# A change to a kernel

A Trainium2 kernel in raw Bass. Each change is traced through the code before it is run; then its result is given, and at the end why.

## The inputs

From the reference program:

~~~python
D_MODEL = 2048
BATCH = 1
SEQ = 256
DEPTH = 2
N_META = 16
N_A = DEPTH // 2
N_B = DEPTH - N_A
HG_KDIM = 128
HG_HEADS = D_MODEL // HG_KDIM
HG_FDIM = HG_HEADS * HG_KDIM
HG_VDIM = D_MODEL // HG_HEADS
CHUNK = 64
FOX_HEADS = 16
FOX_HDIM = D_MODEL // FOX_HEADS
Q_BLOCK = 128
EPS = 1e-6
MASK_VALUE = -1e30
DEPTH_2 = 1
HYENA_WIDTH = 1024
HYENA_ORDER = 2
HYENA_EMB = 33
HYENA_FILTER_HIDDEN = 64
HYENA_FAST_DECAY = 0.3
HYENA_SLOW_DECAY = 1.5
HYENA_TARGET = 1e-2
MLSTM_WIDTH = 1024
MLSTM_HEADS = 4
MLSTM_HEAD_DIM = MLSTM_WIDTH // MLSTM_HEADS
MLSTM_CHUNK = 128
N_MLSTM_GATES = 4 * MLSTM_HEADS
SHORT_CONV = 3
SHORT_CONV_CH = 3 * HYENA_WIDTH + 2 * MLSTM_WIDTH
IN_COLS = SHORT_CONV_CH + 2 * MLSTM_WIDTH + N_MLSTM_GATES + 2 * D_MODEL
FFN_HIDDEN = -(-8 * D_MODEL // (3 * 256)) * 256
RMS_EPS = 1e-6
_drawn_inputs = setup_inputs
def setup_inputs(seed=0):
    out = dict(first_inputs(seed))
    for name, value in second_inputs(seed + 1).items():
        if name != "x":
            out[name + "_2"] = value
    return out
def setup_inputs(seed=0):
    import zlib
    import numpy as np
    out = dict(_drawn_inputs(seed))
    spreads = {}
    factors = {'gamma_lb': 6.844,
     'a_norm': 3.129,
     'a_out_norm': 4.174,
     'kv_norm': 8.0,
     'fox_b_f': 4.451,
     'fox_k_norm': 8.0,
     'b_norm': 8.0,
     'b_q_norm': 8.0,
     'filt_freq1_2': 30.072,
     'filt_freq2_2': 30.968,
     'norm1_w_2': 8.0,
     'w_in_2': 3.483,
     'conv_w_2': 3.466,
     'conv_b_2': 64.0,
     'filt_w1_2': 3.624,
     'filt_b1_2': 4.386,
     'filt_w2_2': 3.616,
     'filt_b2_2': 8.0,
     'filt_w3_2': 3.584,
     'hyena_bias_2': 5.976,
     'mlstm_gate_bias_2': 64.0,
     'w_branch_a_2': 3.52,
     'w_branch_b_2': 64.0,
     'w_out_2': 3.473,
     'norm2_w_2': 64.0,
     'w_gate_up_2': 33.992,
     'w_down_2': 34.008}
    for name, (base, spread) in spreads.items():
        noise = np.random.default_rng([zlib.crc32(name.encode()), seed]).standard_normal(out[name].shape)
        drawn = base * np.exp(spread * noise) if base else spread * noise
        out[name] = jnp.asarray(drawn.astype(out[name].dtype))
    for name, factor in factors.items():
        out[name] = (out[name] * factor).astype(out[name].dtype)
    return out
~~~

## The kernel

This version passes the check below. Parts that the changes do not touch are left out, as marked.

~~~python
from contextlib import ExitStack
import numpy as np
import concourse.bass as bass
from concourse import mybir
F32 = mybir.dt.float32
F32R = mybir.dt.float32r
U32 = mybir.dt.uint32
ALU = mybir.AluOpType
ACT = mybir.ActivationFunctionType
X = mybir.AxisListType.X
P = 128
D = 2048
NT = D // P
META, SEQ = 16, 256
T = META + SEQ
HEADS = 16
HW = 1024
HT = HW // P
MH = 4
FFN = 5632
FT = FFN // P
FILT = 64
EMB = 33
# ... lines 24 to 28 left out
COLS = {}
# ... lines 30 to 34 left out
    COLS[_name] = _n
    _n += _w
NPARAM = _n
# ... lines 38 to 40 left out
ROUND = 1.5 * 2 ** 23
PI_BELOW = 3.1415925
# ... lines 43 to 46 left out
        self.c0, self.pairs, self.k_chunks = Product.chunks, pairs, k_chunks
# ... lines 48 to 62 left out
        self.c0, self.tok0, self.tokens = Product.chunks, tok0, tokens
# ... lines 64 to 68 left out
        self.c0, self.n_tiles, self.tok0, self.tokens = Product.chunks, n_tiles, tok0, tokens
# ... lines 70 to 74 left out
class HeadPlan:
# ... lines 76 to 95 left out
    def tiles_at(self, i, slot):
        before = self.prologue + sum(a + b for a, b in self.fills[:i])
        lower = 0 if i == 0 and slot == 0 else before if slot else before - self.fills[i - 1][1]
        upper = before + slot * self.fills[i][0]
# ... lines 100 to 122 left out
def program(nc, stream, h_in, params, consts, masks_a, mask_fox, mask_ml, dft, windows, z_pos, w1, w2, w3, out):
    prod = layout()
# ... lines 125 to 133 left out
    with ExitStack() as ctx:
        sems = {}
        def S(name):
            if name not in sems:
                sems[name] = ctx.enter_context(nc.semaphore(name))
            return sems[name]
        def sb(stack, name, shape, dt=F32):
            return stack.enter_context(nc.sbuf_tensor(name, shape, dt))
        raw = [sb(ctx, f"raw{i}", [P, CHUNK]) for i in range(RING)]
        hi = [sb(ctx, f"hi{i}", [P, CHUNK], F32R) for i in range(RING)]
        lo = [sb(ctx, f"lo{i}", [P, CHUNK], F32R) for i in range(RING)]
        H = sb(ctx, "H", [P, NT, T])
        par = sb(ctx, "par", [P, NPARAM])
        cst = sb(ctx, "cst", [P, 288])
# ... lines 148 to 154 stand in the diff
        def pc(name, i, rows=slice(0, P)):
            return par[rows, COLS[name] + i:COLS[name] + i + 1]
        def one_hot(i):
            return cst[:, 256 + 15 - i:256 + 31 - i]
        def pick(i, rows):
            return cst[0:rows, i:i + 1].to_broadcast([rows, P])
        with ExitStack() as ph:
            m_VT = sb(ph, "m_VT", [P, 2, HW])
            m_NM = [sb(ph, f"m_NM{s}", [P, 2, SEQ]) for s in range(2)]
            m_W = [sb(ph, f"m_W{s}", [P, 2, SEQ]) for s in range(2)]
            m_P = [sb(ph, f"m_P{s}", [P, 2, SEQ]) for s in range(2)]
# ... lines 166 to 173 stand in the diff
            f_xg = sb(ph, "f_xg", [P, NT, SEQ])
            f_sq = sb(ph, "f_sq", [P, NT, SEQ])
        XH = sb(ctx, "XH", [P, NT, T], F32R)
        XL = sb(ctx, "XL", [P, NT, T], F32R)
        with ExitStack() as ph:
            AQ = sb(ph, "AQ", [P, NT, T])
# ... lines 180 to 187 left out
            AB = sb(ph, "AB", [P, NT, T])
# ... lines 189 to 191 left out
        with ExitStack() as ph:
# ... lines 193 to 203 left out
            with ExitStack() as sub:
                BN = sb(sub, "BN", [P, NT, T])
            with ExitStack() as sub:
                b_R = sb(sub, "b_R", [P, 2, T + SEQ], F32R)
                b_rms = sb(sub, "b_rms", [HEADS, 2, T + SEQ])
                with ExitStack() as early:
# ... lines 210 to 217 stand in the diff
        with ExitStack() as ph:
# ... lines 219 to 235 stand in the diff
            GH = sb(ph, "GH", [P, FT, SEQ], F32R)
# ... lines 237 to 244 left out
        for name in ("a_in", "a_out", "kv", "b_in", "b_out", "w2", "out2", "gate_up"):
            prod[name].x_ready = piece0[name]
        prod["br_b"].x_ready = piece0["branches"]
        prod["br_a"].x_ready = piece0["branches"] + 2
# ... lines 249 to 255 stand in the diff
        def group_done(eng, q, p, gg):
# ... lines 257 to 259 left out
        def follow(eng, q, chunk, before, parts, mid=lambda: None, at=2, early={}):
# ... lines 261 to 304 left out
        def _(gp):
            gp.dma_start(a_m[:, :, :], masks_a).then_inc(S("masks_a_landed"), 16)
            def fold_squares(i, scratch, n):
                for half in range(2):
                    gp.wait_ge(S("squares"), 4 * i + 2 * half + 2)
# ... lines 310 to 312 left out
                gp.wait_ge(S("squares_adding"), 3 * (i - 1) + 2)
                t = scratch[:, 0:4, 0:n]
                gp.tensor_tensor(t, t, scratch[:, 8:12, 0:n], ALU.add).then_inc(S("squares_adding"), 1)
                gp.wait_ge(S("squares_adding"), 3 * (i - 1) + 3)
                t = scratch[:, 0:2, 0:n]
                gp.tensor_tensor(t, t, scratch[:, 2:4, 0:n], ALU.add).then_inc(S("squares_folded"), 1)
            for h in range(HEADS):
                gp.wait_ge(S("a_exp"), 4 * (h + 1))
                w = a_W[h % 2]
                gp.tensor_tensor(w[:, 2, :], AF[:, h, :], w[:, 2, :], ALU.mult).then_inc(S("a_state_in"), 1)
                gp.tensor_tensor(AB[:, h, :], AQ[:, h, :], AB[:, h, :], ALU.mult).then_inc(S("a_state_in"), 1)
            fold_squares(1, AB, T)
            gp.wait_ge(S("xl_ready"), x_split["kv"])
# ... lines 326 to 346 stand in the diff
            n_self = [0]
            def own(ins, name=None, count=None):
                if name is None:
                    n_self[0] += 1
                name, count = name or "act_own", count or n_self[0]
                ins.then_inc(S(name), 1)
                act.wait_ge(S(name), count)
            def chunk(q, p, gg, c):
# ... lines 355 to 357 left out
                act.activation(hi[s][:, :], raw[s][:, :], ACT.Copy).then_inc(hi_ready, 1)
            def prep(k):
                act.wait_ge(landed[k % RING], 16 * (k // RING + 1))
                act.wait_ge(chunk_used, k + 1)
                act.activation(hi[k % RING][:, :], raw[k % RING][:, :], ACT.Copy).then_inc(hi_ready, 1)
# ... lines 363 to 376 left out
            def scaled_input(name, i, scratch, tok0, n):
                act.wait_ge(chunk_used, prod[name].c0 + RING)
# ... lines 379 to 386 left out
            def rms(i, n):
                act.wait_ge(S("sum_ready"), i + 1)
                act.activation(small[:, 0, 0:n], PS[:, sum_bank[i], 0:n], ACT.Sqrt, bias=eps_t[:, :], scale=1.0 / D)\
# ... lines 390 to 396 stand in the diff
                    act.wait_ge(S("xg_ready"), 4 * k + 4)
                    act.activation(XH[:, 4 * k:4 * k + 4, :], AB[:, 4 * k:4 * k + 4, :], ACT.Copy).then_inc(S("xh_ready"), 1)
# ... lines 399 to 499 left out
            follow(act, prod["a_out"], chunk, lambda: None, [(2, nothing)],
                   early={3: a_last, 4: a_rest, 5: a_end, 6: lambda: a_split(3)})
# ... lines 502 to 587 left out
            follow(act, prod["b_out"], chunk, lambda: None, [(2, nothing)],
                   early={3: b_last, 4: lambda: b_split(2), 6: lambda: b_split(3)})
            q = prod["w2"]
            def silu_qk(p, gg):
                act.wait_ge(S("conv_step"), p * 24 + (12 * gg + 12))
                dst = QK[:, bass.ds((p - 3) * 8 + 4 * gg, 4), :]
# ... lines 594 to 598 left out
            def mixers():
# ... lines 600 to 615 left out
                act.activation(m_C[:, :], PS[:, 2, 0:16], ACT.Copy).then_inc(S("m_c"), 1)
                act.wait_ge(S("m_c"), 1)
                for n in range(2 * MH + 1):
# ... lines 619 to 627 left out
                    if n >= 1:
                        h, d = (n - 1) // 2, (n - 1) % 2
                        act.wait_ge(S("m_num"), n)
# ... lines 631 to 655 stand in the diff
                act.wait_ge(S("mixed"), k + 1)
                act.wait_ge(chunk_used, prod["br_a" if k < 2 else "out2"].c0 + RING)
                act.activation(XH[:, 4 * k:4 * k + 4, 0:SEQ], MG[:, 4 * k:4 * k + 4, :], ACT.Copy)\
# ... lines 659 to 668 left out
            def gate_up(p, gg):
# ... lines 670 to 683 left out
        def _(dve):
            n_self = [0]
            def own(ins, name=None, count=None):
                if name is None:
                    n_self[0] += 1
                name, count = name or "dve_own", count or n_self[0]
                ins.then_inc(S(name), 1)
                dve.wait_ge(S(name), count)
            def own_last(ins):
                n_self[0] += 1
                ins.then_inc(S("dve_own"), 1)
            def own_wait():
                dve.wait_ge(S("dve_own"), n_self[0])
# ... lines 697 to 724 left out
            def residual(q, gain, scratch, tok0, n):
                def after(p, gg):
                    group_done(dve, q, p, gg)
                    dst = H[:, p * 8 + 4 * gg:p * 8 + 4 * gg + 4, T - q.tokens:T]
# ... lines 729 to 733 left out
            def scaled_input(name, gain, scratch, tok0, n, missing):
                for k in range(4 - missing, 3):
                    gained(k, gain, scratch, tok0, n)
                dve.wait_ge(chunk_used, prod[name].c0 + RING)
# ... lines 738 to 741 left out
            def lo_piece(name, k, src, n):
                dve.wait_ge(S("xh_ready"), piece0[name] + k + 1)
                dve.tensor_tensor(XL[:, 4 * k:4 * k + 4, 0:n], src, XH[:, 4 * k:4 * k + 4, 0:n].bitcast(F32),
                                  ALU.subtract).then_inc(S("xl_ready"), 1)
            def rms(i, n):
                dve.wait_ge(S("rms_ready"), i + 1)
                own(dve.reciprocal(small[:, 1, 0:n], small[:, 0, 0:n]))
            def split(name, src, n):
                for k in range(4):
                    lo_piece(name, k, src(k), n)
# ... lines 752 to 769 stand in the diff
                    dve.wait_ge(S(f"h_landed{k}"), 16)
                    gained(k, "a_norm", AB, 0, T)
                    lo_piece("a_in", k, AB[:, 4 * k:4 * k + 4, :], T)
# ... lines 773 to 783 left out
            def a_first_sums():
# ... lines 785 to 787 left out
                dve.tensor_tensor(gam[:, 1, :], g0, gam[:, 0, :], ALU.subtract).then_inc(S("gam_diff"), 1)
# ... lines 789 to 851 left out
            def a_states(h):
# ... lines 853 to 859 left out
                for c in range(1, 4):
                    ins = dve.scalar_tensor_tensor(out=ss[:, c, :], in0=ss[:, c - 1, :], scalar=dec[:, h, c:c + 1],
# ... lines 862 to 1020 left out
            def b_clear_late():
                for s in range(2):
                    own_last(dve.memset(b_VT[s][:, 256:384], 0.0))
                own_wait()
                dve.sem_inc(S("b_cleared"), 1)
# ... lines 1026 to 1030 left out
            for k in range(2 * HEADS):
# ... lines 1032 to 1034 left out
                    b_clear()
                if k == 2:
# ... lines 1037 to 1042 stand in the diff
                    b_key_norm(k - HEADS - 2)
                prep(q.c0 + k + 4)
# ... lines 1045 to 1047 left out
            dve.wait_ge(S("f_t"), 1)
# ... lines 1049 to 1079 left out
            tail_b = follow(dve, prod["b_out"], chunk, lambda: None,
                            [(2, residual(prod["b_out"], "norm1", MG, META, SEQ))],
                            early={3: b_last, 4: b_rest, 6: lambda: b_split(3)})
            q = prod["w2"]
            def conv(dst_tiles, tile0):
                rest = MG[:, 2 * NT - GROUP:2 * NT, :]
                def after(p, gg):
# ... lines 1087 to 1091 left out
                    def dst(j, a, b):
                        return dst_tiles[:, bass.ds(p * 8 + (4 * gg + j - tile0), 1), a:b].rearrange("p o t -> p (o t)")
                    def src(j, a, b):
# ... lines 1095 to 1120 left out
            def mlstm():
# ... lines 1122 to 1161 left out
                dve.wait_ge(S("m_num"), 2 * MH)
# ... lines 1163 to 1168 left out
                dve.wait_ge(S("m_nume"), 2 * MH)
                for h in range(MH):
# ... lines 1171 to 1175 left out
                    own_wait()
                    own(dve.tensor_tensor(fw, fw, bw, ALU.add))
                    y = MO[:, 2 * h:2 * h + 2, :]
                    if h == 0:
# ... lines 1180 to 1243 stand in the diff
                for k in (2, 3):
                    lo_piece("branches", k, HY[:, 4 * (k - 2):4 * (k - 2) + 4, :], SEQ)
            def branch(q, second):
                def after(p, gg):
# ... lines 1248 to 1250 left out
                    if second:
                        dve.tensor_tensor(a, a, bank_group(gg, SEQ), ALU.mult).then_inc(bank_free[gg], 1)
                        dve.wait_ge(bank_free[gg], p + (q.use0[gg] + 2))
                        dve.tensor_tensor(a, a, b, ALU.add).then_inc(S("mixed"), 1)
# ... lines 1255 to 1260 left out
            def mixed_piece(k):
                dve.wait_ge(chunk_used, prod["br_a" if k < 2 else "out2"].c0 + RING)
                lo_piece("out2", k, MG[:, 4 * k:4 * k + 4, :], SEQ)
            tail_b = follow(dve, prod["br_b"], chunk, mixers, [(2, branch(prod["br_b"], False))], at=3,
                            early={2: tail_w2})
# ... lines 1266 to 1276 left out
            def gate_up(p, gg):
# ... lines 1278 to 1298 left out
        def _(pe):
# ... lines 1300 to 1303 left out
            def product(q, xh=XH, xl=XL, between={}, pieces=None):
                def pair(p, first):
                    for gg in range(2):
                        pe.wait_ge(bank_free[gg], p + (q.use0[gg] + 1))
                        for c in range(q.k_chunks):
                            s = q.slot(gg, c)
                            pe.wait_ge(lo_ready, q.index(p, gg, c) + (RING + 1))
                            for kk in range(2):
                                k = 2 * c + kk
                                x = q.x_tile + k
                                if first and gg == 0 and k % pieces[2] == 0:
                                    pe.wait_ge(S(pieces[0]), pieces[1] + k // pieces[2] + 1)
                                for j in range(GROUP):
                                    col = slice(512 * kk + 128 * j, 512 * kk + 128 * j + 128)
                                    ins = passes(4 * gg + j, q.tokens, hi[s][:, col], lo[s][:, col],
                                                 xh[:, x, 0:q.tokens], xl[:, x, 0:q.tokens],
                                                 k == 0, k == 2 * q.k_chunks - 1)
                            ins.then_inc(chunk_used, 1)
                            if first and gg == 0 and c in between:
                                between[c]()
                if pieces is None:
                    pieces = ("xl_ready", q.x_ready, 4)
                pair(0, True)
                with pe.Fori(1, q.pairs) as p:
                    pair(p, False)
# ... lines 1329 to 1339 left out
            def columns(q, chunk, bank, col0, kks=range(8), pieces=None):
                tile, c = chunk // 2, chunk % 2
                k0 = q.c0 + chunk
# ... lines 1343 to 1345 left out
                for kk in kks:
# ... lines 1347 to 1350 left out
                    dst = PS[:, bank, col0:col0 + q.tokens]
# ... lines 1352 to 1363 left out
            def squares_sum(i, scratch, n):
                if i < 4:
                    pe.wait_ge(bank_free[1], sums_after[i].use0[1] + 1)
                else:
                    pe.wait_ge(bank_free[0], sums_after[i].use0[0] + 3)
                tiles_left = 2 if i < 4 else NT
                for k in range(tiles_left):
                    if i < 4 and k == 0:
                        pe.wait_ge(S("squares_folded"), i)
                    elif i == 4 and k % 4 == 0:
                        pe.wait_ge(S("squares"), 4 * i + k // 4 + 1)
# ... lines 1375 to 1393 stand in the diff
                if blk == 0:
                    return t[:, 256:384]
                r = slice(0, 128) if rows is None else rows
# ... lines 1397 to 1417 left out
            def a_states(h):
# ... lines 1419 to 1423 left out
                lower, upper = slice(0, 64), slice(64, 128)
# ... lines 1425 to 1431 left out
            def a_outputs(h):
# ... lines 1433 to 1437 left out
                for blk, (a, b, _) in enumerate(blocks):
                    ins = pe.matmul(PS[:, 7, a:b], a_rows(vt, blk), am[:, a:b], start=True, stop=blk == 0)
                    if blk:
                        for half in range(2):
                            c = 2 * (blk - 1) + half
                            cols = slice(a + 64 * half, a + 64 * half + 64)
# ... lines 1444 to 1473 left out
            def a_next_last():
                a_norms(HEADS - 2)
# ... lines 1476 to 1482 stand in the diff
                return ident_r[:, h:h + 1].to_broadcast([P, P])
# ... lines 1484 to 1588 left out
            ins.then_inc(S("f_t"), 1)
# ... lines 1590 to 1599 left out
                    b_outputs(i - 1)
# ... lines 1601 to 1607 stand in the diff
            for b in range(4):
                for k in range(4):
                    t = 4 * (b % 2) + k
                    ins = pe.transpose(PS[:, 4 + b, 128 * k:128 * k + 128], MV[:, t, 128 * (b // 2):128 * (b // 2) + 128], ident)
# ... lines 1612 to 1634 left out
            def m_spread(n):
# ... lines 1636 to 1638 left out
                pe.matmul(PS[:, 2 + n % 2, 0:SEQ], pick(h, MH), MR[:, d, 5, :], start=True, stop=True).then_inc(S("m_spread"), 1)
            m_spread(0)
            m_spread(1)
            for n in range(2 * MH):
# ... lines 1643 to 1654 left out
                for k in range(2):
                    for st in range(2):
                        v = 2 * P * h + P * k
# ... lines 1658 to 1719 stand in the diff
                    ins = pe.matmul(PS[:, h, SEQ * d:SEQ * d + SEQ], pick(h, MH), MR[:, d, 2, :], start=True, stop=True)
# ... lines 1721 to 1741 stand in the diff
    k, n = w.shape
    return w.reshape(k // 256, 2, P, n // 512, 512).transpose(3, 0, 2, 1, 4).reshape(-1, P, CHUNK)
# ... lines 1744 to 1750 left out
def constants():
# ... lines 1752 to 1766 left out
    fox[:, 144:416] = np.where(np.arange(272)[None] <= META + 128 + qi, 0, MASKED)
    ml = np.zeros((P, 2, 2, SEQ), f)
    for st in range(2):
        src = 128 * st + np.arange(P)[:, None]
# ... lines 1771 to 1788 stand in the diff
    w_in = v["w_in_2"][0]
# ... lines 1790 to 1793 left out
    stream = np.concatenate([
# ... lines 1795 to 1799 left out
    h_in = np.concatenate([v["meta"], v["x"][0]]).T.reshape(NT, P, T).transpose(1, 0, 2)
    par = np.zeros((P, NPARAM), np.float32)
# ... lines 1802 to 1804 left out
    for name, key in (("a_norm", "a_norm"), ("a_out_norm", "a_out_norm"), ("kv_norm", "kv_norm"), ("k_norm", "fox_k_norm"),
                      ("b_norm", "b_norm"), ("q_norm", "b_q_norm"), ("norm1", "norm1_w_2"), ("norm2", "norm2_w_2"),
                      ("norm_f", "norm_f_w_2"), ("hyena_bias", "hyena_bias_2"), ("conv_b", "conv_b_2"),
                      ("conv_w", "conv_w_2")):
# ... lines 1809 to 1819 stand in the diff
    import concourse.bacc as bacc
    from concourse.bass_utils import run_bass_kernel_spmd
    nc = bacc.Bacc("TRN2", target_bir_lowering=False, num_devices=1)
    arrays = lay_out({k: np.asarray(a) for k, a in inputs.items()})
# ... lines 1824 to 1829 left out
~~~

## The check

Each version is built for the chip and then run in the instruction-level simulator with its race detector on. The run must end, and the outputs must be finite and agree with the reference within bounds. A version can fail by a data race, a semaphore race, a deadlock, NaN or inf, wrong values, a read of memory that it has not written, or a refusal by the build. The simulator fills memory that was never written with NaN and refuses most reads of bytes that still belong to an earlier tile.

## Change 1, to the kernel above

~~~diff
--- before.py
+++ after.py
@@ -148,7 +148,7 @@
         small = sb(ctx, "small", [P, 2, T])
         eps_t = sb(ctx, "eps_t", [P, 1])
         ident_r = sb(ctx, "ident_r", [P, HEADS], F32R)
-        h2T = sb(ctx, "h2T", [FILT, SEQ])
+        h2T = sb(ctx, "h2T", [P, 2, SEQ])
         ident = cst[:, 0:128]
         ones = cst[:, 128:256]
         PS = ctx.enter_context(nc.psum_tensor("PS", [P, 8, 512], F32))
@@ -166,8 +166,7 @@
             MR = sb(ph, "MR", [MH, 2, 6, SEQ])
         with ExitStack() as ph:
             y_win = sb(ph, "y_win", [P, 2, 2, 512])
-            y_FB = sb(ph, "y_FB", [P, 2, 2, 512])
-            y_SUM = sb(ph, "y_SUM", [P, 2, 512])
+            y_F = sb(ph, "y_F", [P, 2, 2, 512])
             y_K = sb(ph, "y_K", [P, 2, 2, 512])
             y_U = sb(ph, "y_U", [P, 2, 512])
         with ExitStack() as ph:
@@ -210,8 +209,8 @@
                     b_KS = [sb(early, f"b_KS{s}", [P, T]) for s in range(2)]
                     b_QS = [sb(early, f"b_QS{s}", [P, 2, SEQ]) for s in range(2)]
                     zp = sb(early, "zp", [EMB, SEQ])
-                    f_w = sb(early, "f_w", [FILT, 2, FILT])
-                    f_t = sb(early, "f_t", [FILT, 2, SEQ])
+                    f_w = sb(early, "f_w", [FILT, FILT + P])
+                    f_t = sb(early, "f_t", [P, 2, SEQ])
                 with ExitStack() as late:
                     b_VT = [sb(late, f"b_VT{s}", [P, 384]) for s in range(2)]
                     b_L = [sb(late, f"b_L{s}", [P, 416]) for s in range(2)]
@@ -219,17 +218,17 @@
             MG = sb(ph, "MG", [P, 2 * NT, SEQ])
             HY = sb(ph, "HY", [P, 3 * HT, SEQ])
             MO = sb(ph, "MO", [P, HT, SEQ])
+            dftm = sb(ph, "dftm", [P, 4, 2, P])
             with ExitStack() as sub:
                 MV = sb(sub, "MV", [P, HT, SEQ])
                 QK = sb(sub, "QK", [P, 2 * HT, SEQ])
                 ml_m = sb(sub, "ml_m", [P, 2, 2, SEQ])
-                dftm = sb(sub, "dftm", [P, 4, 2, SEQ])
                 m_C = sb(sub, "m_C", [P, 16])
             with ExitStack() as sub:
-                w3_0 = sb(sub, "w3_0", [FILT, 4, 512])
-                y_T = [sb(sub, f"y_T{s}", [P, 2, 512]) for s in range(2)]
-                w3_1 = sb(sub, "w3_1", [FILT, 4, 512])
-            w3_t = (w3_0, w3_1)
+                y_w3 = sb(sub, "y_w3", [P, 2, HW])
+                y_V = sb(sub, "y_V", [P, 2, 2, 512])
+                y_T = sb(sub, "y_T", [P, 2, 2, 512])
+                y_Z = sb(sub, "y_Z", [P, 2, 2, 512])
         with ExitStack() as ph:
             with ExitStack() as sub:
                 g_scratch = sb(sub, "g_scratch", [P, NT, SEQ])
@@ -249,7 +248,7 @@
         prod["b_in"].full_rms = True
         sums_after = [prod["a_in"], prod["kv"], prod["w2"], prod["gate_up"], prod["down"]]
         sum_bank = (7, 7, 7, 7, 3)
-        y_back_bank = (0, 0, 0, 4)
+        y_banks = {"input": 0, "sum": 2, "difference": 4, "filter": 4, "output": 6}
         landed = [S(f"chunk_landed{s}") for s in range(RING)]
         hi_ready, lo_ready, chunk_used = S("hi_ready"), S("lo_ready"), S("chunk_used")
         bank_free = [S("bank_free0"), S("bank_free1")]
@@ -326,21 +325,16 @@
             gp.dma_start(fox_m[:, :], mask_fox).then_inc(S("mask_fox_landed"), 16)
             gp.wait_ge(S("xl_ready"), x_split["b_in"])
             gp.dma_start(zp[:, :], z_pos).then_inc(S("mlp_landed"), 16)
-            gp.dma_start(f_w[0:EMB, 0, :], w1).then_inc(S("mlp_landed"), 16)
-            gp.dma_start(f_w[:, 1, :], w2).then_inc(S("mlp_landed"), 16)
+            gp.dma_start(f_w[0:EMB, 0:FILT], w1).then_inc(S("mlp_landed"), 16)
+            gp.dma_start(f_w[:, FILT:FILT + P], w2).then_inc(S("mlp_landed"), 16)
             gp.wait_ge(S("xl_ready"), x_split["w2"])
             gp.dma_start(ml_m[:, :, :, :], mask_ml).then_inc(S("mask_ml_landed"), 16)
             gp.dma_start(dftm[:, :, :, :], dft).then_inc(S("dft_landed"), 16)
             fold_squares(2, MG, SEQ)
-            w3_halves = w3.rearrange("p (b h n) -> h p b n", h=2, n=512)
             gp.wait_ge(S("m_vt"), 4)
-            gp.dma_start(w3_0[:, :, :], w3_halves[0]).then_inc(S("w3_landed0"), 16)
+            gp.dma_start(y_w3[:, :, :], w3).then_inc(S("w3_landed"), 16)
             gp.wait_ge(S("m_num"), 2 * MH)
-            gp.dma_start(y_win[:, :, :, :], windows[:, :, :, 0:512]).then_inc(S("window_landed0"), 16)
-            gp.wait_ge(S("m_out"), MH)
-            gp.dma_start(w3_1[:, :, :], w3_halves[1]).then_inc(S("w3_landed1"), 16)
-            gp.wait_ge(S("y_windowed"), 4 * 2)
-            gp.dma_start(y_win[:, :, :, :], windows[:, :, :, 512:1024]).then_inc(S("window_landed1"), 16)
+            gp.dma_start(y_win[:, :, :, :], windows).then_inc(S("window_landed"), 16)
             fold_squares(3, g_scratch, SEQ)
         @block.scalar
         def _(act):
@@ -390,7 +384,8 @@
                     .then_inc(S("rms_ready"), 1)
             def filter_sine(layer):
                 act.wait_ge(S("f_arg"), layer + 1)
-                act.activation(h2T[:, :] if layer else f_t[:, 1, :], f_t[:, 0, :], ACT.Sin)\
+                rows = slice(0, P if layer else FILT)
+                act.activation(h2T[:, 0, :] if layer else f_t[rows, 1, :], f_t[rows, 0, :], ACT.Sin)\
                     .then_inc(S("f_sin"), 1)
             def a_piece(k):
                 def do():
@@ -631,25 +626,35 @@
                         act.activation(QK[:, 8 * d + 2 * h:8 * d + 2 * h + 2, :],
                                        PS[:, 4 + d, :].rearrange("p (a t) -> p a t", a=2), ACT.Copy)\
                             .then_inc(S("m_nume"), 1)
-                def turned(u):
-                    act.wait_ge(S("y_ut"), u + 1)
-                    act.activation(y_U[:, :, :], PS[:, 2:4, :], ACT.Copy).then_inc(S("y_u"), 1)
-                def spectrum(u):
-                    for part in range(2):
-                        act.wait_ge(S("y_spec"), 2 * u + part + 1)
-                        if u and part == 0:
-                            act.wait_ge(S("y_prod"), u)
-                        act.activation(y_K[:, part, :, :], PS[:, 4 + 2 * part:6 + 2 * part, :], ACT.Copy)\
-                            .then_inc(S("y_k"), 1)
+                def turned(v):
+                    act.wait_ge(S("y_ut"), v + 1)
+                    if v:
+                        act.wait_ge(S("y_us"), v)
+                    act.activation(y_U[:, :, :], PS[:, 0:2, :], ACT.Copy).then_inc(S("y_u"), 1)
+                def first_half(name, dst, bank, v):
+                    act.wait_ge(S(f"y_{name}A"), v + 1)
+                    if v:
+                        act.wait_ge(S("y_prod"), v)
+                    act.activation(dst[:, :, 1, :], PS[:, bank:bank + 2, :], ACT.Copy).then_inc(S(f"y_{name}a"), 1)
+                def low_half(name, dst, bank, v):
+                    act.wait_ge(S(f"y_{name}s"), v + 1)
+                    act.activation(dst[:, :, 0, :], PS[:, bank:bank + 2, :], ACT.Copy).then_inc(S(f"y_{name}l"), 1)
                 turned(0)
-                spectrum(0)
-                for u in range(1, 4):
-                    spectrum(u)
-                    turned(u)
+                first_half("k", y_K, y_banks["filter"], 0)
+                first_half("u", y_V, y_banks["input"], 0)
+                low_half("k", y_K, y_banks["filter"], 0)
+                for v in range(4):
+                    low_half("u", y_V, y_banks["input"], v)
+                    if v < 3:
+                        turned(v + 1)
+                        first_half("k", y_K, y_banks["filter"], v + 1)
+                        first_half("u", y_V, y_banks["input"], v + 1)
+                        low_half("k", y_K, y_banks["filter"], v + 1)
+                act.wait_ge(S("y_prod"), 4)
                 for k in range(4):
                     src = (MO if k < 2 else HY)[:, 4 * (k % 2):4 * (k % 2) + 4, :]
-                    if k == 2:
-                        act.wait_ge(S("y_out"), 4)
+                    if k >= 2:
+                        act.wait_ge(S("y_out"), k + 1)
                     act.activation(XH[:, 4 * k:4 * k + 4, 0:SEQ], src, ACT.Copy).then_inc(S("xh_ready"), 1)
             follow(act, prod["br_b"], chunk, mixers, [(2, nothing)], at=3, early={2: tail_w2})
             def mixed_piece(k):
@@ -752,18 +757,25 @@
             dve.sem_inc(lo_ready, RING)
             dve.memset(eps_t[:, :], EPS).then_inc(S("eps_set"), 1)
             dve.wait_ge(S("params_landed"), 16)
-            rows = slice(0, FILT)
             def filter_argument(layer):
                 dve.wait_ge(S("f_mm"), layer + 1)
-                own(dve.tensor_scalar(f_t[:, 0, :], PS[rows, 4, 0:SEQ], pc(f"filt_b{layer + 1}", 0, rows),
+                rows = slice(0, P if layer else FILT)
+                arg, turns = f_t[rows, 0, :], f_t[rows, 1, :]
+                own(dve.tensor_scalar(arg, PS[rows, 4, 0:SEQ], pc(f"filt_b{layer + 1}", 0, rows),
                                       pc(f"filt_f{layer + 1}", 0, rows), ALU.add, ALU.mult))
-                own(dve.tensor_scalar(f_t[:, 1, :], f_t[:, 0, :], 1 / (2 * np.pi), ROUND, ALU.mult, ALU.add))
-                own(dve.tensor_scalar(f_t[:, 1, :], f_t[:, 1, :], -ROUND, None, ALU.add))
+                own(dve.tensor_scalar(turns, arg, 1 / (2 * np.pi), ROUND, ALU.mult, ALU.add))
+                own(dve.tensor_scalar(turns, turns, -ROUND, None, ALU.add))
                 for part in (TWO_PI_A, TWO_PI_B, TWO_PI_C):
-                    own(dve.scalar_tensor_tensor(out=f_t[:, 0, :], in0=f_t[:, 1, :], scalar=-part, in1=f_t[:, 0, :],
-                                                 op0=ALU.mult, op1=ALU.add))
-                dve.tensor_scalar(f_t[:, 0, :], f_t[:, 0, :], PI_BELOW, -PI_BELOW, ALU.min, ALU.max)\
-                    .then_inc(S("f_arg"), 1)
+                    own(dve.scalar_tensor_tensor(out=arg, in0=turns, scalar=-part, in1=arg, op0=ALU.mult, op1=ALU.add))
+                dve.tensor_scalar(arg, arg, PI_BELOW, -PI_BELOW, ALU.min, ALU.max).then_inc(S("f_arg"), 1)
+            def filter_rows():
+                dve.wait_ge(S("f_sin"), 2)
+                upper = slice(FILT, P)
+                own(dve.memset(h2T[upper, 0, 0:1], 0.0))
+                own_last(dve.tensor_copy(h2T[0:FILT, 1, :], h2T[0:FILT, 0, :]))
+                own_last(dve.tensor_scalar(h2T[upper, 1, :], h2T[upper, 0, :], -1.0, None, ALU.mult))
+                own_wait()
+                dve.sem_inc(S("h2_ready"), 1)
             q = prod["a_in"]
             def a_piece(k):
                 def do():
@@ -1037,6 +1049,8 @@
                     b_mid()
                 if k in (8, 14):
                     filter_argument(k // 14)
+                if k == HEADS:
+                    filter_rows()
                 if k == HEADS + 1:
                     b_inverse(1, 0, T)
                 if k >= HEADS + 2:
@@ -1180,64 +1194,62 @@
                         dve.wait_ge(S("m_o"), 2)
                     dve.tensor_tensor(y, y, fw, ALU.mult).then_inc(S("m_out"), 1)
             def hyena():
-                def windowed(u):
-                    if u % 2 == 0:
-                        dve.wait_ge(S(f"window_landed{u // 2}"), 16)
-                    for b in range(4):
-                        dve.wait_ge(S("y_filt"), 4 * u + b + 1)
-                        if u and b == 0:
-                            dve.wait_ge(S("y_spec"), 2 * u)
-                        dve.tensor_tensor(y_FB[:, b // 2, b % 2, :], PS[:, 4 + b, :], y_win[:, b // 2, b % 2, :],
-                                          ALU.mult).then_inc(S("y_windowed"), 1)
-                    dve.wait_ge(S("y_windowed"), 4 * (u + 1))
-                    own(dve.tensor_tensor(y_SUM[:, :, :], y_FB[:, 0, :, :], y_FB[:, 1, :, :], ALU.add),
-                        "y_sums", 2 * u + 1)
-                    dve.tensor_tensor(y_FB[:, 0, :, :], y_FB[:, 0, :, :], y_FB[:, 1, :, :], ALU.subtract)\
-                        .then_inc(S("y_sums"), 1)
-                def spectra_product(u):
-                    dve.wait_ge(S("y_uspec"), u + 1)
-                    dve.wait_ge(S("y_k"), 2 * u + 2)
-                    if u:
-                        dve.wait_ge(S("y_inv"), u)
-                    n_parts = 2 if u == 3 else 1
-                    for part in range(n_parts):
-                        w = 512 // n_parts
-                        cols = slice(w * part, w * part + w)
-                        uc, us = PS[:, 2:4, cols], PS[:, 0:2, cols]
-                        t0, t1 = (y_T[i][:, :, cols] for i in range(2))
-                        k0, k1 = (y_K[:, i, :, cols] for i in range(2))
-                        own_last(dve.tensor_tensor(t0, uc, k0, ALU.mult))
-                        own_last(dve.tensor_tensor(t1, us, k1, ALU.mult))
-                        own_wait()
-                        own(dve.tensor_tensor(t0, t0, t1, ALU.subtract), "y_spectrum", 2 * (u + part) + 1)
-                        own_last(dve.tensor_tensor(t1, uc, k1, ALU.mult))
-                        own_last(dve.tensor_tensor(k0, us, k0, ALU.mult))
-                        own_wait()
-                        own(dve.tensor_tensor(t1, t1, k0, ALU.add), "y_spectrum", 2 * (u + part) + 2)
-                    dve.sem_inc(S("y_prod"), 1)
-                def gated(u):
-                    half, o = u // 2, u % 2
-                    dve.wait_ge(S("y_inv"), u + 1)
+                def windowed(v):
+                    if v == 0:
+                        dve.wait_ge(S("window_landed"), 16)
+                    else:
+                        dve.wait_ge(S("y_ks"), v)
+                    for part, bank in enumerate((y_banks["sum"], y_banks["difference"])):
+                        dve.wait_ge(S("y_filt"), 4 * v + 2 * part + 2)
+                        dve.tensor_tensor(y_F[:, part, :, :], PS[:, bank:bank + 2, :], y_win[:, v % 2, :, :], ALU.mult)\
+                            .then_inc(S("y_windowed"), 1)
+                def high_half(name, dst, bank, v):
+                    dve.wait_ge(S(f"y_{name}a"), v + 1)
+                    dve.wait_ge(S(f"y_{name}s"), v + 1)
+                    own(dve.scalar_tensor_tensor(out=dst[:, :, 1, :], in0=dst[:, :, 1, :], scalar=2.0,
+                                                 in1=PS[:, bank:bank + 2, :], op0=ALU.mult, op1=ALU.subtract),
+                        f"y_{name}h", v + 1)
+                def spectra_product(v):
+                    dve.wait_ge(S("y_kl"), v + 1)
+                    dve.wait_ge(S("y_ul"), v + 1)
+                    uc, us, kc, ks, t0, t1 = (t[:, i] for t in (y_V, y_K, y_T) for i in range(2))
+                    own_last(dve.tensor_tensor(t0, uc, kc, ALU.mult))
+                    own_last(dve.tensor_tensor(t1, us, ks, ALU.mult))
+                    own_wait()
+                    own_last(dve.tensor_tensor(t0, t0, t1, ALU.subtract))
+                    own_last(dve.tensor_tensor(kc, us, kc, ALU.mult))
+                    own_wait()
+                    own(dve.tensor_tensor(t1, uc, ks, ALU.mult))
+                    own(dve.tensor_tensor(t1, t1, kc, ALU.add), "y_prod", v + 1)
+                    if v:
+                        dve.wait_ge(S("y_inv"), v)
+                    for part, op in enumerate((ALU.add, ALU.subtract)):
+                        dve.tensor_tensor(y_Z[:, :, part, :], y_T[:, :, 0, :], y_T[:, :, 1, :], op).then_inc(S("y_z"), 1)
+                def gated(v):
+                    half, o = v % 2, v // 2
+                    dve.wait_ge(S("y_inv"), v + 1)
                     for j in range(4):
                         t = 4 * half + j
                         own_last(dve.scalar_tensor_tensor(out=HY[:, t, :], in0=HY[:, t, :],
                                                           scalar=pc("hyena_bias", HT * o + t),
-                                                          in1=PS[:, y_back_bank[u] + j // 2,
+                                                          in1=PS[:, y_banks["output"] + j // 2,
                                                                  SEQ * (j % 2):SEQ * (j % 2) + SEQ],
                                                           op0=ALU.mult, op1=ALU.add))
                     own_wait()
                     y = HY[:, 4 * half:4 * half + 4, :]
                     own(dve.tensor_tensor(y, y, HY[:, HT * (o + 1) + 4 * half:HT * (o + 1) + 4 * half + 4, :],
-                                          ALU.mult), "y_out", u + 1)
+                                          ALU.mult), "y_out", v + 1)
                 windowed(0)
-                for u in range(4):
-                    if u < 3:
-                        windowed(u + 1)
-                    spectra_product(u)
-                    if u == 3:
+                for v in range(4):
+                    high_half("k", y_K, y_banks["filter"], v)
+                    high_half("u", y_V, y_banks["input"], v)
+                    spectra_product(v)
+                    if v < 3:
+                        windowed(v + 1)
+                    else:
                         for k in range(2):
                             lo_piece("branches", k, MO[:, 4 * k:4 * k + 4, :], SEQ)
-                    gated(u)
+                    gated(v)
             def mixers():
                 mlstm()
                 hyena()
@@ -1375,19 +1387,19 @@
                     ins = pe.matmul(PS[:, sum_bank[i], 0:n], ones, scratch[:, k, 0:n], start=k == 0,
                                     stop=k == tiles_left - 1)
                 ins.then_inc(S("sum_ready"), 1)
-                if i < 4:
-                    pe.wait_ge(S("rms_ready"), i + 1)
+            def root_read(i):
+                return lambda: pe.wait_ge(S("rms_ready"), i + 1)
             pe.sem_inc(chunk_used, RING)
             pe.sem_inc(bank_free[0], 1)
             pe.sem_inc(bank_free[1], 1)
             def filter_layer_1():
                 pe.wait_ge(S("mlp_landed"), 48)
                 pe.wait_ge(bank_free[1], prod["b_in"].use0[1] + 1)
-                pe.matmul(PS[0:FILT, 4, 0:SEQ], f_w[0:EMB, 0, :], zp[:, :], start=True, stop=True).then_inc(S("f_mm"), 1)
+                pe.matmul(PS[0:FILT, 4, 0:SEQ], f_w[0:EMB, 0:FILT], zp[:, :], start=True, stop=True).then_inc(S("f_mm"), 1)
             def filter_layer_2():
                 pe.wait_ge(S("f_sin"), 1)
                 pe.wait_ge(S("f_arg"), 1)
-                pe.matmul(PS[0:FILT, 4, 0:SEQ], f_w[:, 1, :], f_t[:, 1, :], start=True, stop=True).then_inc(S("f_mm"), 1)
+                pe.matmul(PS[:, 4, 0:SEQ], f_w[:, FILT:FILT + P], f_t[0:FILT, 1, :], start=True, stop=True).then_inc(S("f_mm"), 1)
             product(prod["a_in"], between={6: squares_sum_first, 7: lambda: pe.wait_ge(S("rms_ready"), 1)})
             blocks = ((0, 16, 0), (16, 144, 0), (144, 272, 128))
             def a_rows(t, blk, rows=None):
@@ -1476,7 +1488,7 @@
                 a_outputs(HEADS - 1)
             pe.wait_ge(S("a_zout"), HEADS)
             product(prod["a_out"], between={0: a_next_last, 1: lambda: a_norms(HEADS - 1)})
-            product(prod["kv"], between={5: lambda: squares_sum(1, AB, T)})
+            product(prod["kv"], between={5: lambda: squares_sum(1, AB, T), 7: root_read(1)})
             mini(prod["fl"])
             q = prod["b_in"]
             def pick_r(h):
@@ -1601,7 +1613,7 @@
             b_turn(HEADS - 1)
             pe.wait_ge(S("b_z"), HEADS // 2)
             product(prod["b_out"], between={1: lambda: b_outputs(HEADS - 1)})
-            product(prod["w2"], between={5: lambda: squares_sum(2, MG, SEQ)})
+            product(prod["w2"], between={5: lambda: squares_sum(2, MG, SEQ), 7: root_read(2)})
             mini(prod["gates"])
             for gg in range(2):
                 pe.wait_ge(bank_free[gg], prod["br_b"].use0[gg] + (1 if gg else 0))
@@ -1658,62 +1670,67 @@
                         ins = pe.matmul(PS[:, 4 + d, SEQ * k:SEQ * k + SEQ], m_VT[:, st, v:v + P], w[:, st, :],
                                         start=st == 0, stop=st == 1)
                 ins.then_inc(S("m_num"), 1)
-            cos_f, sin_f, cos_i, sin_i = range(4)
             pe.wait_ge(S("dft_landed"), 16)
-            def y_spectrum(bank, m, src):
-                for f in range(2):
+            def y_filters(v):
+                if v == 0:
+                    pe.wait_ge(S("w3_landed"), 16)
+                    pe.wait_ge(S("h2_ready"), 1)
+                else:
+                    pe.wait_ge(S("y_windowed"), 2 * v)
+                    pe.wait_ge(S("y_kl"), v)
+                    pe.wait_ge(S("y_kh"), v)
+                for part, bank in enumerate((y_banks["sum"], y_banks["difference"])):
                     for k in range(2):
-                        ins = pe.matmul(PS[:, bank + f, :], dftm[:, m, k, 128 * f:128 * f + 128], src[:, k, :],
-                                        start=k == 0, stop=k == 1)
+                        pe.matmul(PS[:, bank + k, :], h2T[:, part, k::2], y_w3[:, v // 2, 512 * (v % 2):512 * (v % 2) + 512],
+                                  start=True, stop=True).then_inc(S("y_filt"), 1)
+            def y_even(bank, src):
+                for m in range(2):
+                    ins = pe.matmul(PS[:, bank + m, :], dftm[:, m, 0, :], src[m][:, 0, :], start=True, stop=True)
                 return ins
-            def y_filters(u):
-                if u % 2 == 0:
-                    pe.wait_ge(S(f"w3_landed{u // 2}"), 16)
-                if u:
-                    pe.wait_ge(S("y_k"), 2 * u)
-                for b in range(4):
-                    pe.matmul(PS[:, 4 + b, :], h2T[:, 128 * (b % 2):128 * (b % 2) + 128],
-                              w3_t[u // 2][:, 2 * (u % 2) + b // 2, :], start=True, stop=True)\
-                        .then_inc(S("y_filt"), 1)
-            def y_filter_spectra(u):
-                pe.wait_ge(S("y_sums"), 2 * u + 1)
-                y_spectrum(4, cos_f, y_SUM).then_inc(S("y_spec"), 1)
-                pe.wait_ge(S("y_sums"), 2 * u + 2)
-                y_spectrum(6, sin_f, y_FB[:, 0]).then_inc(S("y_spec"), 1)
-            def y_turn(u):
-                if u:
-                    pe.wait_ge(S("y_prod"), u)
-                if u % 2:
-                    pe.wait_ge(S("y_out"), u)
+            def y_odd(bank, src):
+                for m in range(2):
+                    ins = pe.matmul(PS[:, bank + m, :], dftm[:, m, 1, :], src[m][:, 1, :], start=False, stop=True,
+                                    skip_group_check=True)
+                return ins
+            y_filter = (y_F[:, 0], y_F[:, 1])
+            y_input = (y_U, y_U)
+            def y_filter_even(v):
+                pe.wait_ge(S("y_windowed"), 2 * v + 2)
+                y_even(y_banks["filter"], y_filter).then_inc(S("y_kA"), 1)
+            def y_filter_odd(v):
+                pe.wait_ge(S("y_ka"), v + 1)
+                y_odd(y_banks["filter"], y_filter).then_inc(S("y_ks"), 1)
+            def y_turn(v):
+                if v:
+                    pe.wait_ge(S("y_ul"), v)
+                    pe.wait_ge(S("y_uh"), v)
+                if v >= 2:
+                    pe.wait_ge(S("y_out"), v - 1)
                 for k in range(2):
                     for j in range(4):
-                        ins = pe.transpose(PS[:, 2 + k, 128 * j:128 * j + 128],
-                                           HY[:, 4 * (u // 2) + j, 128 * k:128 * k + 128], ident)
+                        ins = pe.transpose(PS[:, y_banks["input"] + k, 128 * j:128 * j + 128],
+                                           HY[:, 4 * (v % 2) + j, k::2], ident)
                 ins.then_inc(S("y_ut"), 1)
-            def y_input_spectrum(u):
-                pe.wait_ge(S("y_u"), u + 1)
-                if u:
-                    pe.wait_ge(S("y_out"), u)
-                y_spectrum(2, cos_f, y_U)
-                y_spectrum(0, sin_f, y_U).then_inc(S("y_uspec"), 1)
-            def y_back(u):
-                pe.wait_ge(S("y_spectrum"), 2 * u + 2)
-                if u == 3:
-                    pe.wait_ge(S("y_k"), 2 * u + 2)
+            def y_input_even(v):
+                pe.wait_ge(S("y_u"), v + 1)
+                y_even(y_banks["input"], y_input).then_inc(S("y_uA"), 1)
+            def y_input_odd(v):
+                pe.wait_ge(S("y_ua"), v + 1)
+                y_odd(y_banks["input"], y_input).then_inc(S("y_us"), 1)
+            def y_back(v):
+                pe.wait_ge(S("y_z"), 2 * v + 2)
+                if v:
+                    pe.wait_ge(S("y_out"), v)
                 for j in range(4):
-                    if u == 3 and j == 2:
-                        pe.wait_ge(S("y_spectrum"), 2 * u + 4)
-                    n = 0
-                    for part, m in enumerate((cos_i, sin_i)):
-                        for f in range(2):
-                            ins = pe.matmul(PS[:, y_back_bank[u] + j // 2, SEQ * (j % 2):SEQ * (j % 2) + SEQ],
-                                            y_T[part][:, f, 128 * j:128 * j + 128], dftm[:, m, f, :],
-                                            start=n == 0, stop=n == 3)
-                            n += 1
+                    for k in range(2):
+                        c0 = SEQ * (j % 2) + k
+                        for m in range(2):
+                            ins = pe.matmul(PS[:, y_banks["output"] + j // 2, c0:c0 + SEQ - 1:2],
+                                            y_Z[:, m, k, 128 * j:128 * j + 128], dftm[:, 2 + m, k, :],
+                                            start=m == 0, stop=m == 1)
                 ins.then_inc(S("y_inv"), 1)
             pe.wait_ge(S("m_nume"), 2 * MH)
             pe.wait_ge(S("m_den"), 1)
-            y_filters(0)
             pe.wait_ge(S("m_rden"), 1)
             for h in range(MH):
                 for d in range(2):
@@ -1721,21 +1738,25 @@
                 ins.then_inc(S("m_rspread"), 1)
             pe.wait_ge(S("m_out"), MH)
             y_turn(0)
-            y_filter_spectra(0)
-            y_filters(1)
-            for u in range(4):
-                y_input_spectrum(u)
-                if u < 3:
-                    y_filter_spectra(u + 1)
-                y_back(u)
-                if u < 2:
-                    y_filters(u + 2)
-                if u < 3:
-                    y_turn(u + 1)
+            y_filters(0)
+            y_filter_even(0)
+            y_input_even(0)
+            y_filter_odd(0)
+            for v in range(4):
+                if v < 3:
+                    y_filters(v + 1)
+                y_input_odd(v)
+                if v < 3:
+                    y_turn(v + 1)
+                y_back(v)
+                if v < 3:
+                    y_filter_even(v + 1)
+                    y_input_even(v + 1)
+                    y_filter_odd(v + 1)
             product(prod["br_b"], between={3: lambda: pe.wait_ge(S("y_out"), 4)})
             product(prod["br_a"])
             product(prod["out2"])
-            product(prod["gate_up"], between={5: lambda: squares_sum(3, g_scratch, SEQ)})
+            product(prod["gate_up"], between={5: lambda: squares_sum(3, g_scratch, SEQ), 7: root_read(3)})
             product(prod["down"], GH, GL, pieces=("gl_ready", 0, 4))
             squares_sum(4, f_sq, SEQ)
 def tiles(w):
@@ -1771,18 +1792,16 @@
         tgt = np.arange(SEQ)[None]
         ml[:, 0, st] = np.where(src <= tgt, 0, MASKED)
         ml[:, 1, st] = np.where(src >= tgt, 0, MASKED)
-    ang = 2 * np.pi * (np.arange(SEQ)[None] + 0.5) * np.arange(SEQ)[:, None] / (2 * SEQ)
-    dft = np.stack([np.cos(ang), np.sin(ang), np.cos(ang).T / SEQ, np.sin(ang).T / SEQ])
-    dft = dft.reshape(4, 2, P, SEQ).transpose(2, 0, 1, 3).astype(f)
+    t = 2 * np.arange(P)[:, None] + np.arange(2)[None]
+    ang = 2 * np.pi * t[:, :, None] * (np.arange(P) + 0.5) / (2 * SEQ)
+    dft = np.stack([np.cos(ang), np.sin(ang), np.cos(ang).T / SEQ, np.sin(ang).T / SEQ], 1).astype(f)
     pos = np.linspace(0, 1, SEQ, dtype=f)[:, None]
     omega = (f(2 * np.pi) * np.arange(SEQ, dtype=f) / f(SEQ)).astype(f)
     ang = omega[:, None] * np.linspace(1e-4, (EMB - 1) // 2 - 1, (EMB - 1) // 2, dtype=f)[None]
     z_pos = np.concatenate([pos, np.cos(ang), -np.sin(ang)], 1).T
     decay = np.linspace(np.log(1e-2) / 1.5, np.log(1e-2) / 0.3, HW, dtype=f)
     win = np.exp(-pos * np.abs(decay)[None])
-    windows = np.stack([win, win])
-    windows[1, 0] = 0
-    windows = windows.reshape(2, 2, P, HW).transpose(2, 0, 1, 3)
+    windows = win.reshape(P, 2, 2, 512).transpose(0, 2, 1, 3)
     return {n: np.ascontiguousarray(a, f) for n, a in
             dict(consts=consts, masks_a=masks_a, mask_fox=fox, mask_ml=ml, dft=dft, windows=windows, z_pos=z_pos).items()}
 def lay_out(v):
@@ -1809,11 +1828,12 @@
         put(name, v[key])
     for i in range(2):
         put(f"gamma{i}", v["gamma_lb"][i])
-        par[:FILT, COLS[f"filt_b{i + 1}"]] = v[f"filt_b{i + 1}_2"][0]
-        par[:FILT, COLS[f"filt_f{i + 1}"]] = v[f"filt_freq{i + 1}_2"][0]
+        par[:, COLS[f"filt_b{i + 1}"]] = np.tile(v[f"filt_b{i + 1}_2"][0], 2)
+        par[:, COLS[f"filt_f{i + 1}"]] = np.tile(v[f"filt_freq{i + 1}_2"][0], 2)
     par[:HEADS, COLS["b_f"]] = v["fox_b_f"]
     par[gate_at, COLS["gate_b"]] = v["mlstm_gate_bias_2"].reshape(16)
-    arrays = dict(stream=stream, h_in=h_in, params=par, w1=v["filt_w1_2"][0], w2=v["filt_w2_2"][0], w3=v["filt_w3_2"][0])
+    arrays = dict(stream=stream, h_in=h_in, params=par, w1=v["filt_w1_2"][0], w2=np.tile(v["filt_w2_2"][0], (1, 2)),
+                  w3=v["filt_w3_2"][0].reshape(FILT, 2, 2, HW).transpose(2, 0, 1, 3).reshape(P, 2, HW))
     return {n: np.ascontiguousarray(a) for n, a in {**arrays, **constants()}.items()}
 _ARGS = ["stream", "h_in", "params", "consts", "masks_a", "mask_fox", "mask_ml", "dft", "windows", "z_pos", "w1", "w2", "w3"]
 def kernel(**inputs):
~~~

### Trace

1. Hunks in order.
- `h2T` becomes [P,2,SEQ].
- `y_F` replaces `y_FB` and `y_SUM`.
- `f_w` becomes [64,192], `f_t` [P,2,SEQ].
- `dftm` [P,4,2,P] moves ahead of `MV`; new `y_w3`, `y_V`, `y_T`, `y_Z`.
- `y_banks`: input 0-1, sum 2-3, difference and filter 4-5, output 6-7.
- GpSimd: new `f_w` slices; one DMA each for `y_w3` and `y_win`.
- ACT `filter_sine`: 128 rows on layer 1.
- ACT `turned`, `first_half`, `low_half`; semaphores `y_kA/ka/ks/kl`, `y_uA/ua/us/ul`; new waits before the `XH` copies.
- DVE `filter_argument` rows; `filter_rows` increments `h2_ready`, called at `k == HEADS`.
- DVE `windowed`, `high_half` (`y_kh`, `y_uh`), `spectra_product`, `gated`.
- PE: the `rms_ready` wait becomes `root_read` at chunk 7 (kv, w2, gate_up); layer 2 writes 128 partitions of bank 4.
- PE: even and odd DFT halves, strided `y_back`, new order.
- Host: `dft`, `windows`, `par`, `w2`, `w3` laid out anew.

2. Space and aliasing. The y phase falls from 32 to 28 KiB, under the 32 KiB m phase. `XH` is allocated after these phases are closed, and moves only with `h2T` (+1 KiB). The MG phase was 64 + 36 KiB; it is now 64 + 4 + max(28, 32) = 100 KiB. The total cannot be formed. `y_w3` (8 KiB) lies on `MV`, behind `gp.wait_ge(S("m_vt"), 4)`. `y_win` lies on `m_VT`, behind `m_num` 8. `y_V`, `y_T` lie on `QK`; `y_K`, `y_U` on `m_P` and `MR`; all are first written downstream of `pe.wait_ge(S("m_out"), MH)`. What lay earlier under the new place of `dftm` is in lines left out.

3. Filter MLP. `w2` tiled to [64,128] gives 128 output partitions; `par` is tiled to match. `filter_sine(1)` writes all of `h2T[:, 0, :]`. `filter_rows` waits `f_sin` 2, zeroes column 0 of the upper rows under `own`, then fills both halves of `h2T[:, 1, :]`. PE waits `h2_ready`. Each DVE operation keeps its inputs in one start quadrant. The call site of `filter_sine(1)` is left out.

4. `root_read`. `squares_sum` writes bank 7 after chunk 5 of gg 0. With 16 k-tiles there are 8 chunks, so `between[7]` runs before gg 1 touches banks 4-7. ACT's read of bank 7 is therefore still guarded.

5. Does the schedule advance? PE: `y_turn(0)`, `y_filters(0)` (`y_filt` 4), `y_filter_even(0)` needs `y_windowed` 2, given by `windowed(0)`. `y_input_even(0)` needs `y_u` 1 from `turned(0)`. `y_filter_odd(0)` needs `y_ka` 1. Trip v=0: `y_filters(1)` needs `y_kl` 1 and `y_kh` 1; ACT reaches `low_half("k")` after `y_uA` 1, already given. `y_turn(1)` needs `y_ul` 1, `y_uh` 1, both after `y_us` 1. `y_back(0)` needs `y_z` 2 from `spectra_product(0)`. `y_filter_even(1)` needs `y_windowed` 4, next on DVE. Trip v=2: `y_turn(3)` needs `y_out` 2; `gated(1)` needs `y_inv` 2, issued in trip 1. Trip v=3: `y_prod` 4 releases the `XH` copies that `lo_piece` awaits. No cycle appears.

6. Banks 4-5 after the odd half. `y_filter_odd(0)` ends in `.then_inc(S("y_ks"), 1)`. ACT `low_half("k", ..., 0)`: `act.wait_ge(S(f"y_{name}s"), v + 1)`, then it reads `PS[:, bank:bank + 2, :]` with bank 4. DVE `high_half("k", ..., 0)`: waits `y_ka` 1 and `y_ks` 1, then reads `in1=PS[:, bank:bank + 2, :]`, also bank 4. Does anything order these two readers? `y_ka` covers only `first_half`. `y_kl` is first awaited on DVE in `spectra_product`, after both `high_half` calls. ACT never waits on `y_kh`. One increment releases both engines onto the same two banks, all four quadrants. The Trainium skill, page "PSUM — Partial Sum Buffer", states that any two different engines on one bank and quadrant at once collide, a ScalarE read with a VectorE read included, and that colliding readers mostly get wrong data. The pair is unordered from v=0.

7. Banks 0-1 repeat the pattern: `low_half("u")` and `high_half("u")` both start on `y_us` v+1, and ACT never waits on `y_uh`. That makes eight unordered pairs over four trips.

8. Other PSUM pairs. `first_half` reads between `y_kA` and PE's wait on `y_ka`; that page allows a synchronised read of a partial sum. `y_odd` with `start=False` adds onto bits set by `y_even`, and no other start hits those banks between. `y_filters(v)` waits for `y_windowed` 2v, `y_kl` and `y_kh`. `y_back(v)` waits `y_out` v before reusing banks 6-7. Its slices: c0 = 257 gives 257:512:2, 128 columns inside the bank. Each two-matmul group finishes before the next start clears bits, and clearing leaves the data. `br_b` gg 0 reaches banks 0-3 through `xl_ready`, downstream of `y_prod` 4; gg 1 follows `y_out` 4.

9. SBUF reuse. `y_U`: `turned(v)` waits `y_us` v. `y_F`: `windowed(v)` waits `y_ks` v. `y_K`, `y_V`: `first_half` waits `y_prod` v, and `low_half` follows it on ACT, writing slot 0 while DVE writes slot 1. `y_Z`: `dve.wait_ge(S("y_inv"), v)`. `y_T` is rewritten after `gated` has waited on `y_inv`, which follows `y_z`. `HY`: v=2 turns half 0 after `y_out` 1, v=3 half 1 after `y_out` 2; the `XH` pieces 2 and 3 wait `y_out` 3 and 4, the second-order outputs. Each reuse has its line.

10. Values. With t = 2p+k and frequency 255-f the angle is πt - θ. Cosine gives A - B, which `2A - (A+B)` produces. Sine gives -(A - B), so the stored high sines are both negated: `t0` is unchanged and `t1` is negated. The inverse sine basis carries -(-1)^t, which cancels the sign, so add for even t and subtract for odd t serves both rows of `y_Z`. `ang.T` is indexed (f,k,p), as `dftm[:, 2 + m, k, :]` needs. The old split `(b h n)` made b = (order, direction); `transpose(2, 0, 1, 3)` stacks direction on partitions, matching `h2T`. The zeroed column replaces `windows[1, 0] = 0`. The arithmetic agrees with the old form.

11. Weighing. Shapes, liveness, SBUF ordering and values hold in the printed lines. The fault found is that of steps 6 and 7: ACT and DVE reading the same banks with no order on any schedule, first at banks 4-5 on `y_ks` 1. Whether the race detector reports two reads as a conflict the Trainium skill does not say, which leaves room for a pass. The forecast is a PSUM bank conflict reported as a data race.

Verdict before the run: it fails with a data race (chance of passing: 36 in 100).

### Result

The version failed with a data race.

~~~text
PsumBankConflict: PSUM bank conflict (core 0): Activation READ(PS) and the earlier DVE READ(PS) both use PSUM bank 4, partitions 0-31, and nothing orders them: the earlier instruction is DVE instruction #1362 and engine Activation is only synchronized with DVE instructions through #1361.
Prior Instruction I-6399 : DVE TensorScalarPtr wait:S[y_ks]>=1 out=[dt.float32@y_K_set+512:[[2048, 128], [1024, 2], [1, 512]]] in=[dt.float32@y_K_set+512:[[2048, 128], [1024, 2], [1, 512]], 2, dt.float32@PS_set+2048:[[4096, 128], [1, 1024]]] op0=AluOpType.mult reverse0=False op1=AluOpType.subtract reverse1=False apply_transpose=False is_tensor_scalar_addr=False is_scalar_tensor_tensor=True is_tensor_tensor_scan=False negate_second_output=False  update:S[y_kh]++1
Current Instruction I-2390 : ACT Activation wait:S[y_ks]>=1 out=[dt.float32@y_K_set:[[2048, 128], [1024, 2], [1, 512]]] in=[dt.float32@PS_set+2048:[[4096, 128], [1, 1024]], 0, 1, 0] func=ActivationFunctionType.Copy  update:S[y_kl]++1
~~~

## Trying a fix

Step 6 found this fault: I-6399 is DVE `high_half("k")`, I-2390 is ACT `low_half("k")`, both released by `y_ks` 1 onto bank 4. Step 7 names the `y_us` twin. `low_half` must wait for `y_kh` or `y_uh`; its one body covers both.

~~~diff
--- before.py
+++ after.py
@@ -639,4 +639,5 @@
                 def low_half(name, dst, bank, v):
                     act.wait_ge(S(f"y_{name}s"), v + 1)
+                    act.wait_ge(S(f"y_{name}h"), v + 1)
                     act.activation(dst[:, :, 0, :], PS[:, bank:bank + 2, :], ACT.Copy).then_inc(S(f"y_{name}l"), 1)
                 turned(0)
~~~

Both `high_half` reads now finish before the ACT read of the same banks, for every v. No cycle shows: `high_half` needs only the `a` and `s` counts, `first_half` runs before `low_half` on ACT, and `gated(v)` needs `y_back(v)`, which PE issues before `y_input_even(v + 1)`. The remaining risk is a second fault the first hid, such as the moved `dftm` or the value tolerance, resting partly on lines left out. Chance of passing: 80 in 100.

The patched version passed the check.

The run confirms that with the ACT wait on the DVE count no conflict, deadlock or wrong value is left in the simulator; the patched version was not run on a chip. The patch cures the fault for banks 4-5 and 0-1. It gives up only the freedom of `low_half` to read before `high_half`. The reverse order, `high_half` waiting for `y_{name}l`, is another place to mend it. The banks 0-1 pair was not tested alone.

## Why change 1 failed

The rule that decides the case comes from the Trainium skill, page "PSUM — Partial Sum Buffer": two different engines may not access one bank and quadrant at once, a ScalarE read with a VectorE read included. Before the change each spectrum had one reader: ACT's `spectrum` for the filter, DVE's `spectra_product` for the input.

A chip could give wrong results where the two reads overlap in time: that page reports `PSUM_COLLISION` (status 1004) and mostly wrong data for colliding readers; not run on a chip.

The trace in hindsight. Step 6 decided it and holds. Step 7's second fault, banks 0-1 on `y_us`, shows in no run, since the check stopped earlier; the patched version lacks it, as the wait on `y_{name}h` sits in the body that both names share. The result settles step 11's doubt: the checker reports two reads. The patched version keeps the layout and arithmetic, and its pass supports steps 2, 5, 9 and 10 in the simulator only. Step 2 (earlier contents under `dftm`), step 3 (call site of `filter_sine(1)`) and step 4 (8 chunks per group) rested on left-out lines.

To carry over. When a change has ScalarE and VectorE both evacuate one matmul result, check that for each PSUM bank and quadrant that both read, one read is ordered after the other's completion, by a direct wait or through another engine's waits. A shared wait on the matmul's semaphore releases both onto the bank together, and two reads collide as well.
